# A change to a kernel

A Trainium2 kernel in raw Bass. Each change is traced through the code before it is run; then its result is given, and at the end why.

## The inputs

From the reference program:

~~~python
D_MODEL = 1024
BATCH = 1
SEQ = 1024
DEPTH = 2
CHUNK = 64
CONV_WIDTH = 512
CONV_GROUPS = 8
CONV_K = 3
RWKV_WIDTH = 512
RWKV_HEAD = 64
RWKV_HEADS = RWKV_WIDTH // RWKV_HEAD
D_DECAY_LORA = 64
D_AAA_LORA = 64
D_GATE_LORA = 128
A_COLS = 3 * CONV_WIDTH
RWKV_COLS = 3 * RWKV_WIDTH + D_DECAY_LORA + D_AAA_LORA + D_GATE_LORA
EVEN_IN_COLS = A_COLS + RWKV_COLS
EVEN_MIX_WIDTH = CONV_WIDTH + RWKV_WIDTH
N_HEADS = 16
N_KV_HEADS = 2
GROUP = N_HEADS // N_KV_HEADS
HEAD_DIM = 64
WINDOW = 128
WINDOW_CHUNKS = WINDOW // CHUNK
BAND = WINDOW_CHUNKS * CHUNK
QKV_COLS = (N_HEADS + 2 * N_KV_HEADS) * HEAD_DIM
D_FF = 4 * D_MODEL
EPS = 1e-6
LNX_EPS = 64e-5
NEG_INF = -1e30
N_EVEN = (DEPTH + 1) // 2
N_ODD = DEPTH // 2
kernel_name = "hybrid_conv_rwkv7_swa_sink_encoder"
_drawn_inputs = setup_inputs
def setup_inputs(seed: int = 0) -> dict:
    key = jax.random.key(seed)
    ks = jax.random.split(key, 32)
    nrm = lambda k, shape, scale: jax.random.normal(k, shape, jnp.float32) * scale
    d = D_MODEL
    return {
        "x": nrm(ks[0], (BATCH, SEQ, d), 1.0),
        "norm_mix": 1.0 + nrm(ks[1], (DEPTH, d), 0.02),
        "norm_mlp": 1.0 + nrm(ks[2], (DEPTH, d), 0.02),
        "mlp_up": nrm(ks[3], (DEPTH, d, D_FF), d ** -0.5),
        "mlp_down": nrm(ks[4], (DEPTH, D_FF, d), D_FF ** -0.5),
        "w_in_ab": nrm(ks[5], (N_EVEN, d, EVEN_IN_COLS), d ** -0.5),
        "conv_w": nrm(ks[6], (N_EVEN, CONV_K, CONV_WIDTH), CONV_K ** -0.5),
        "shift_mu": jax.random.uniform(ks[7], (N_EVEN, RWKV_COLS), jnp.float32),
        "w0": jax.random.uniform(ks[8], (N_EVEN, RWKV_WIDTH), jnp.float32, -3.0, 1.0),
        "w_decay2": nrm(ks[9], (N_EVEN, D_DECAY_LORA, RWKV_WIDTH), 0.5 * D_DECAY_LORA ** -0.5),
        "a0": nrm(ks[10], (N_EVEN, RWKV_WIDTH), 0.1),
        "w_aaa2": nrm(ks[11], (N_EVEN, D_AAA_LORA, RWKV_WIDTH), 0.5 * D_AAA_LORA ** -0.5),
        "w_gate2": nrm(ks[12], (N_EVEN, D_GATE_LORA, RWKV_WIDTH), D_GATE_LORA ** -0.5),
        "k_k": 0.85 + nrm(ks[13], (N_EVEN, RWKV_WIDTH), 0.05),
        "k_a": 1.0 + nrm(ks[14], (N_EVEN, RWKV_WIDTH), 0.05),
        "r_k": nrm(ks[15], (N_EVEN, RWKV_HEADS, RWKV_HEAD), 0.1),
        "lnx_w": 1.0 + nrm(ks[16], (N_EVEN, RWKV_WIDTH), 0.02),
        "lnx_b": nrm(ks[17], (N_EVEN, RWKV_WIDTH), 0.02),
        "w_out_ab": nrm(ks[18], (N_EVEN, EVEN_MIX_WIDTH, d), EVEN_MIX_WIDTH ** -0.5),
        "w_qkv": nrm(ks[19], (N_ODD, d, QKV_COLS), d ** -0.5),
        "q_gain": 1.0 + nrm(ks[20], (N_ODD, HEAD_DIM), 0.02),
        "k_gain": 1.0 + nrm(ks[21], (N_ODD, HEAD_DIM), 0.02),
        "sinks": nrm(ks[22], (N_ODD, N_HEADS), 0.5),
        "w_o": nrm(ks[23], (N_ODD, N_HEADS * HEAD_DIM, d), (N_HEADS * HEAD_DIM) ** -0.5),
    }
def setup_inputs(seed=0):
    import zlib
    import numpy as np
    out = dict(_drawn_inputs(seed))
    spreads = {}
    factors = {'w_decay2': 3.162,
     'a0': 3.376,
     'k_k': 8.0,
     'k_a': 3.184,
     'lnx_w': 8.0,
     'lnx_b': 8.0,
     'q_gain': 8.0,
     'k_gain': 8.0,
     'sinks': 4.662}
    for name, (base, spread) in spreads.items():
        noise = np.random.default_rng([zlib.crc32(name.encode()), seed]).standard_normal(out[name].shape)
        drawn = base * np.exp(spread * noise) if base else spread * noise
        out[name] = __import__('jax').numpy.asarray(drawn.astype(out[name].dtype))
    for name, factor in factors.items():
        out[name] = (out[name] * factor).astype(out[name].dtype)
    return out
~~~

## The kernel

This version passes the check below. Parts that the changes do not touch are left out, as marked.

~~~python
from contextlib import ExitStack
import numpy as np
import concourse.bass as bass
from concourse import mybir
from concourse.alu_op_type import AluOpType as ALU
ACT = mybir.ActivationFunctionType
AXX = mybir.AxisListType.X
F32 = mybir.dt.float32
F32R = mybir.dt.float32r
P = 128
D = 1024
S = 1024
KD = D // P
HALF = 512
NT = S // P
RH = 64
# ... lines 17 to 22 left out
WIN = 192
GF = 4
NG = 4096 // P // GF
C_ID, C_BLK, C_ONE, C_MU, C_MX, C_M0, C_RST, C_DIST = 0, 128, 256, 384, 640, 1408, 1536, 2048
C_END = C_DIST + 2 * WIN
V_MIX, V_MLP, V_MU, V_W0, V_A0, V_KK, V_KA, V_RK, V_LW, V_LB, V_CW, V_QG, V_KG = (
# ... lines 29 to 37 left out
def shape_constants():
    c = np.zeros((P, C_END), np.float32)
    i = np.arange(P)
    row, col = i[:, None], i[None, :]
# ... lines 42 to 56 left out
    first = seen & (key >= RH)
    c[:, C_DIST + WIN:C_END] = np.where(first, dist, np.float32(1e34))
    return c
def hybrid_trunk(nc, x, norm_mix, norm_mlp, mlp_up, mlp_down, w_in_ab, conv_w, shift_mu, w0,
# ... lines 61 to 64 left out
    def at(name, shape, kb, dt=F32):
        return nc.alloc_sbuf_tensor_at(name, [P] + shape, dt, offset=base + int(kb * 1024))
    X = at("residual", [KD, S], 0)
# ... lines 68 to 74 left out
    RKV = at("rkv", [12, S], 120)
    WA = at("decay_aaa_in", [S], 168)
    GL = at("gate_in", [S], 172)
# ... lines 78 to 80 left out
    CON = at("constants", [C_END], 189)
    LOR = at("lora_w", [3, 4 * P], 197)
    VT = at("vectors", [96], 203)
# ... lines 84 to 89 left out
    NR = at("key_norms", [2 * NP_], 188.84375)
    VR = at("group_norms", [2 * NP_], 188.875)
    RI = at("rms_inverse", [S], 203.5)
# ... lines 93 to 99 stand in the diff
    BK = at("b_k_dec", [2, 2, 4, P], 40)
    VC = at("v_chunk", [2, 4, P], 48)
    BON = at("bonus", [2, 4, P], 52)
# ... lines 103 to 112 left out
    SS = at("state", [4, P], 184)
# ... lines 114 to 131 left out
    with ExitStack() as ctx:
        PS = ctx.enter_context(nc.psum_tensor("ps", [P, 8, HALF], F32))
        def sem(name):
            return ctx.enter_context(nc.semaphore(name))
        w_load = [sem("w_load0"), sem("w_load1")]
        w_hi, w_lo = sem("w_hi_done"), sem("w_lo_done")
        acc_done = sem("acc_done")
        acc_free = [sem("acc_free0"), sem("acc_free1")]
        h_hi, h_lo = sem("h_hi_done"), sem("h_lo_done")
        const_in, late_in, x_in = sem("const_in"), sem("late_const_in"), [sem(f"x_in{j}") for j in range(4)]
        lora_zero, dist_in = sem("lora_pads_zero"), sem("distances_in")
        vec_t, vec_ok, eps_set = sem("vectors_transposed"), sem("vectors_ready"), sem("eps_set")
        pads_zero, conv_zero, shift_zero = sem("attn_pads_zero"), sem("conv_zero"), sem("shift_zero")
        x_tr, x_ev, x_gain = sem("x_transposed"), sem("x_evacuated"), sem("x_gained")
        block = ctx.enter_context(nc.Block())
        seq = {"act": sem("act_waited"), "pool": sem("pool_waited"), "dve": sem("dve_waited")}
        def waited(engine, name):
            engine.sem_inc(seq[name], 1)
        ident = CON[:, C_ID:C_ID + P]
        blk = CON[:, C_BLK:C_BLK + P]
        ones = CON[:, C_ONE:C_ONE + P]
        def vb(row, n=4, m=P):
# ... lines 154 to 156 left out
        def acc(a_slot, half=None):
# ... lines 158 to 161 left out
        win = w_in_ab[0].rearrange("(k p) n -> p k n", p=P)
# ... lines 163 to 167 left out
        def load_unit(sp, slot, u, src, k=8):
            sp.wait_ge(w_lo, u + 1)
            sp.dma_start(WR[:, slot].rearrange("p (k n) -> p k n", k=k), src).then_inc(w_load[slot], 16)
        def split_hi(act, slot, n, need):
            act.wait_ge(w_load[slot], 16 * n + 16)
            act.wait_ge(acc_done, need)
            nc.scalar.copy(WH[:, slot], WR[:, slot]).then_inc(w_hi, 1)
        def split_lo(dve, slot, u):
            dve.wait_ge(w_hi, u + 1)
            nc.vector.tensor_tensor(WL[:, slot], WR[:, slot], WH[:, slot].bitcast(F32),
                                    ALU.subtract).then_inc(w_lo, 1)
# ... lines 179 to 183 left out
        def load_mlp(sp, l):
            u0, _ = STAGE[f"mlp{l}"]
            with sp.Fori(0, NG) as g:
                for j in range(4):
                    load_unit(sp, j % 2, u0 + 8 * g + j, wup[l][:, :, bass.ds(g * 512 + j * P, P)])
                for d in range(4):
                    src = wdn[l][bass.ds(g, 1)].rearrange("a p k n -> p (a k) n")
                    load_unit(sp, d % 2, u0 + 8 * g + 4 + d, src[:, :, 256 * d:256 * d + 256], k=4)
        def product(t, slot, a_slot, a_half, u, nk, step, off, xh, xl, ready=None, order=None,
                    new_unit=True, between=None):
# ... lines 194 to 197 left out
            for n, k in enumerate(order):
# ... lines 199 to 204 left out
                for ww, xx in ((w_h, xh), (w_h, xl), (w_l, xh)):
                    first, last = n == 0 and ww is w_h and xx is xh, n == nk - 1 and ww is w_l
                    for half in range(2):
                        m = nc.tensor.matmul(acc(a_slot, half), ww,
                                             xx[:, k, half * HALF:(half + 1) * HALF],
                                             start=first, stop=last)
            m.then_inc(acc_done, 1)
        def dense_pe(t, name, units, order=None, loops=None):
            u0, a0_ = STAGE[name]
            fill = H_FILL[name]
            with t.Fori(0, units // 2) as i:
                for j in range(2):
# ... lines 217 to 226 stand in the diff
                            between=between if j == 0 else None)
                for m in range(8):
# ... lines 229 to 238 stand in the diff
        x_sq = sem("x_squared")
        NORMS = {"in": 0, "mlp0": 1, "qkv": 2, "mlp1": 3}
        def chunk_done(engine, name, k):
            a_next = STAGE[name][1] if name in STAGE else A_END
            engine.wait_ge(acc_free[k % 2], (a_next - 8 + k) // 2 + 2)
        def residual_done(engine, name):
            chunk_done(engine, name, KD - 1)
        def norm_pool(pool, name):
            base = 13 * (NORMS[name] - 1)
            TT = nc.gpsimd.tensor_tensor
            for k in range(KD - 1):
# ... lines 250 to 252 left out
                TT((ST1 if k else ST2)[:, 0:S], X[:, k], X[:, k], ALU.mult).then_inc(sq_pool, 1)
# ... lines 254 to 256 left out
        def norm_act(act, name, row):
            n, f = NORMS[name], H_FILL[name]
            act.wait_ge(acc_done, STAGE[name][1] + 2)
            for k in range(KD):
                chunk_done(act, name, k)
                nc.scalar.activation(Hh[:, k], X[:, k], ACT.Copy, scale=VT[:, row + k:row + k + 1]).then_inc(h_hi, 1)
                if k == 0:
                    chunk_done(act, name, KD - 1)
                    nc.scalar.activation(ST0[:, 0:S], X[:, KD - 1], ACT.Square).then_inc(sq_last, 1)
# ... lines 266 to 269 left out
        def rms_root(act, sums):
            nc.scalar.activation(RIV[:, 0:NT], sums, ACT.Sqrt, bias=VT[:, 90:91], scale=1.0 / D).then_inc(rms_done, 1)
        def rms_spread(act, n):
            act.wait_ge(rinv_tr, n + 1)
            nc.scalar.copy(RI[:, :], PS[:, 4:6, :].rearrange("p b n -> p (b n)")).then_inc(ri_done, 1)
# ... lines 275 to 305 left out
        def bank(n):
            return PS[:, n, :].rearrange("p (a m) -> p a m", m=P)
        def scale_out(dve, dst, slot):
            nc.vector.tensor_tensor(dst, acc2(slot), RI[:, :], ALU.mult).then_inc(acc_free[slot], 1)
        def h_lo_split(dve, f, k, src, pos=None):
            pos = k if pos is None else pos
            dve.wait_ge(h_hi, 8 * f + pos + 1)
            nc.vector.tensor_tensor(Hl[:, k], src, Hh[:, k].bitcast(F32), ALU.subtract).then_inc(h_lo, 1)
        relu_sq, act_hi = sem("relu_squared"), sem("mlp_hi_done")
        def mlp_act(act, l, g, last=False):
            u0, a0_ = STAGE[f"mlp{l}"]
            ag, n = a0_ + 12 * g, 4 * NG * l + 4 * g
            need = [None, ag + 2, ag + 3, ag + 4, ag + 5, ag + 6, ag + 8, ag + 10, ag + 13]
            for j in range(8):
                if not (last and j == 7):
                    split_hi(act, (j + 1) % 2, u0 // 2 + 4 * g + (j + 1) // 2, need[j + 1])
                if j < 4:
                    act.wait_ge(acc_free[j % 2], a0_ // 2 + 6 * g + j // 2 + 2)
                    nc.scalar.activation(ST1[:, 0:S], ST0[:, 0:S], ACT.Square).then_inc(relu_sq, 1)
                    act.wait_ge(relu_sq, n + j + 1)
                    nc.scalar.copy(ACh[:, j], ST1[:, 0:S]).then_inc(act_hi, 1)
        def mlp_dve(dve, l, g, last=False):
            u0, a0_ = STAGE[f"mlp{l}"]
            ag, n = a0_ + 12 * g, 4 * NG * l + 4 * g
            for j in range(8):
                if not (last and j == 7):
                    split_lo(dve, (j + 1) % 2, u0 + 8 * g + j + 1)
                if j < 4:
                    dve.wait_ge(acc_done, ag + j + 3)
# ... lines 335 to 339 left out
                else:
                    for m in (2 * (j - 4), 2 * (j - 4) + 1):
                        dve.wait_ge(acc_done, ag + 4 + m + 3)
# ... lines 343 to 349 left out
        def residual_dve(dve, name, units):
            u0, a0_ = STAGE[name]
            with dve.Fori(0, units // 2) as i:
                for j in range(2):
                    split_lo(dve, 1 - j, u0 + 2 * i + j + 1)
                    dve.wait_ge(acc_done, a0_ + 2 * i + j + 3)
                    xk = X[:, bass.ds(2 * i + j, 1), :]
                    nc.vector.tensor_tensor(xk, xk, acc2(j).unsqueeze(1), ALU.add).then_inc(acc_free[j], 1)
        conv_step, conv_done, ya_out = sem("conv_step"), sem("conv_done"), sem("ya_out")
        gl_free = sem("conv_output_left")
# ... lines 360 to 372 stand in the diff
            dve.wait_ge(conv_zero, 1)
            dve.wait_ge(ri_done, 1)
            with dve.Fori(0, 2) as i:
                for q in range(2):
                    for r in range(3):
                        j = 3 * q + r
                        split_lo(dve, (j + 1) % 2, 6 * i + j + 1)
                        dve.wait_ge(acc_done, 6 * i + j + 3)
# ... lines 381 to 387 left out
                    nc.vector.tensor_tensor(cu[:, 2:S + 2], ST1[:, 0:S], WA[:, :], ALU.mult).then_inc(conv_step, 1)
                    dve.wait_ge(conv_step, 4 * g + 1)
                    dve.wait_ge(gl_free, g + 1)
                    nc.vector.tensor_scalar(GL[:, :], cu[:, 2:S + 2], w[2], None, ALU.mult).then_inc(conv_step, 1)
                    for n in (1, 0):
                        dve.wait_ge(conv_step, 4 * g + 3 - n)
                        nc.vector.scalar_tensor_tensor(GL[:, :], cu[:, n:S + n], w[n], GL[:, :], ALU.mult,
                                                       ALU.add).then_inc(conv_step, 1)
                    dve.wait_ge(conv_step, 4 * g + 4)
                    nc.vector.tensor_tensor(GL[:, :], GL[:, :], ST0[:, 0:S], ALU.mult).then_inc(conv_done, 1)
            dve.wait_ge(conv_done, 5)
# ... lines 399 to 422 stand in the diff
            def __init__(self, name, steps):
                self.sem, self.steps, self.next = sem(name), steps, 0
            def done(self, instruction, step):
                assert self.steps[self.next] == step, (self.steps[self.next], step)
                self.next = (self.next + 1) % len(self.steps)
                instruction.then_inc(self.sem, 1)
            def wait(self, engine, chunk, step):
                engine.wait_ge(self.sem, len(self.steps) * chunk + (self.steps.index(step) + 1))
        two = (0, 1)
# ... lines 432 to 453 left out
        state_zero, ar_zero = sem("state_zero"), sem("a_r_pads_zero")
# ... lines 455 to 462 left out
        SQO = ZZ.rearrange("p (a m) -> p a m", m=P)
        def at_start(tile, n):
            return isinstance(tile, int) and tile < n
        def is_first(c):
            return at_start(c, 1)
# ... lines 468 to 475 left out
        def by_head(ap, cols):
            return (ap.rearrange("p a (g m) -> p (a g) m", m=RH), cols.unsqueeze(2).to_broadcast([P, 2 * NP_, RH]))
        def prep_pool_step(pool, e, s, place):
            TT = nc.gpsimd.tensor_tensor
            if place == HEAD[0]:
                if not is_first(e):
                    prep_pe.wait(pool, e - 1, "za")
# ... lines 483 to 488 stand in the diff
                prep_pool.done(TT(G1M[:, s], over(blk, 4), GS[:, s, 0].unsqueeze(2).to_broadcast([P, 4, P]),
                                  ALU.mult), "g1m")
            if place == 2:
                prep_dve.wait(pool, e, "k2")
                waited(pool, "pool")
# ... lines 494 to 526 left out
        def prep_act_step(act, e, s, place):
# ... lines 528 to 536 left out
            if place == 0:
# ... lines 538 to 540 left out
                prep_act.wait(act, e, "e1")
                prep_act.done(A(T3[:, :], T3[:, :], ACT.Exp, scale=KAPPA), "e2")
            if place == 1:
                prep_act.done(A(T4[:, :], T4[:, :], ACT.Exp, scale=-KAPPA), "e1x")
                prep_pe.wait(act, e, "n2")
                prep_act.done(A(NR[:, :], PS[:, 7, 0:2 * NP_], ACT.Sqrt), "nrm")
            if place == "root":
                prep_dve.wait(act, e, "rcp")
                dst, src = by_head(T6[:, :], NR[:, :])
# ... lines 550 to 556 stand in the diff
                    prep_act.done(nc.scalar.copy(ARP[rows, :, par], AR[rows, s]), f"pad{par}")
        def prep_dve_step(dve, e, s, place):
            V, TT, STT = prep_dve, nc.vector.tensor_tensor, nc.vector.scalar_tensor_tensor
            k = part(e, 4)
            if place == HEAD[0]:
                if not is_first(e):
# ... lines 563 to 630 left out
        def out_act_step(act, o, place):
            if place == 0:
                out_dve.wait(act, o, "d")
                waited(act, "act")
# ... lines 635 to 639 left out
            if place == "root":
                out_dve.wait(act, o, "rcp")
                dst, src = by_head(SQO, VR[:, :])
                out_act.done(nc.scalar.copy(dst, src), "spread")
        def out_pool_step(pool, o, place):
            oo = part(o, 4)
            if place == 4:
                out_dve.wait(pool, o, "m1")
                waited(pool, "pool")
                out_pool.done(nc.gpsimd.tensor_tensor(oo, oo, vb(V_LW), ALU.mult), "m2")
        def out_dve_step(dve, o, s, place):
            O, TT = out_dve, nc.vector.tensor_tensor
            oo = part(o, 4)
# ... lines 653 to 661 left out
            if place == (4, 1):
                out_pool.wait(dve, o, "m2")
                prep_pool.wait(dve, o, "lb")
                waited(dve, "dve")
                O.done(TT(oo, oo, BON[:, s], ALU.add), "m4")
            if place == (5, 0):
                O.wait(dve, o, "m4")
                out_pe.wait(dve, o, "gate")
                waited(dve, "dve")
                O.done(TT(part(o, 0), oo, bank(6), ALU.mult), "yb")
        def chunk_pe(t, c, s, prep, outp):
# ... lines 673 to 675 left out
            for q in range(4):
                for p in range(4):
                    src = (AR[:, s, p, 0], BK[:, s, 0, p], BK[:, s, 1, p], VC[:, s, p])[q]
# ... lines 679 to 893 left out
        def mixed_act(act, k):
# ... lines 895 to 898 left out
            nc.scalar.copy(Hh[:, k], mixed_source(k)).then_inc(h_hi, 1)
# ... lines 900 to 907 left out
        qk_sq, qk_ms, qk_sd, qk_rc, qk_ex, qk_tr, qk_norm = (
            sem("qk_squared"), sem("qk_mean_square"), sem("qk_root"), sem("qk_inverted"), sem("qk_expanded"),
            sem("qk_inverse_transposed"), sem("qk_normed"))
        k2_in, v_tr, v_tok = sem("k2_in"), sem("v_transposed"), sem("v_token_major")
# ... lines 912 to 948 left out
        def qkv_act(act):
            u0, a0_ = STAGE["qkv"]
            def inverse_root(n, slot):
                act.wait_ge(qk_norm, 3 if at_start(n, 2) and n == 1 else n + 1)
                nc.scalar.activation(SQB[slot], STB[slot], ACT.Square).then_inc(qk_sq, 1)
# ... lines 954 to 959 left out
            def step(j, slot, i, n):
                split_hi(act, slot, u0 // 2 + i + 1, a0_ + j + 3)
                if n is not None:
                    act.wait_ge(acc_free[slot], a0_ // 2 + i + 2)
# ... lines 964 to 973 left out
        def qkv_dve(dve):
            u0, a0_ = STAGE["qkv"]
            def stage(j, slot, n, dst):
                dve.wait_ge(acc_done, a0_ + j + 3)
# ... lines 978 to 995 left out
            for kv in two:
                rows = slice(RH * kv, RH * kv + RH)
# ... lines 998 to 1003 left out
            for n in (0, 1, 2):
                rows = 4 if n < 2 else 1
                nc.vector.tensor_copy(VTOK[:, 4 * n:4 * n + rows], bank((6, 7, 5)[n])[:, 0:rows]).then_inc(v_tok, 1)
# ... lines 1007 to 1009 left out
            with dve.Fori(0, 3) as i:
                stage(2 * i + 3, 1, 2 * i + 2, STB[1])
                split_lo(dve, 1, u0 + 2 * i + 5)
                norm(2 * i + 2, 1, q(2 * i + 1))
                stage(2 * i + 4, 0, 2 * i + 3, STB[0])
                split_lo(dve, 0, u0 + 2 * i + 6)
                norm(2 * i + 3, 0, q(2 * i + 2))
            stage(9, 1, 8, STB[1])
# ... lines 1018 to 1028 stand in the diff
        slopes = [2.0 ** (-8.0 * (h + 1) / NQ) for h in range(NQ)]
        def score_banks(g):
            return PS[:, 2 * (g % 2):2 * (g % 2) + 2, 0:2 * WIN]
        def q_tile(pool, tile, s):
            if not at_start(tile, 2):
                sc_pe.wait(pool, tile - 2, "sc3")
                waited(pool, "pool")
            q_pool.done(nc.gpsimd.tensor_copy(QST[:, s], Q[:, :, bass.ds(tile * P, P)]), "q")
        def v_tile(pool, tile, s):
            if not at_start(tile, 2):
                pv_pe.wait(pool, tile - 2, "pv")
                waited(pool, "pool")
            v_pool.done(nc.gpsimd.tensor_copy(VST[:, s], VTOK[:, bass.ds(tile, 2), :]), "v")
        def score_products(t, tile, s, g):
# ... lines 1043 to 1047 left out
                sc_dve.wait(t, tile - 1, f"b{g + 2}")
            for j in two:
                m = nc.tensor.matmul(score_banks(g)[:, j].rearrange("p (a m) -> p a m", a=2), QST[:, s, 2 * g + j],
# ... lines 1051 to 1057 stand in the diff
            if g > 0:
                pv_act.wait(t, tile, f"e{g - 1}")
                pv_dve.wait(t, tile, f"e{g - 1}")
            for j in range(4):
                m = nc.tensor.transpose(bank(4)[:, j], PP[:, s, 4 * g + j, 0:P], ident)
# ... lines 1063 to 1066 left out
        def value_products(t, tile, s):
            pv_act.wait(t, tile, "e3")
            pv_dve.wait(t, tile, "e3")
# ... lines 1070 to 1091 left out
        def round_dve(dve, new, old, s):
            o = 1 - s
            first = C_DIST + WIN if at_start(new, 1) else C_DIST
            dist = CON[:, first:first + WIN]
            for g in range(4):
# ... lines 1097 to 1112 left out
                if old is not None:
                    if g == 0:
                        sc_act.wait(dve, old, "sink")
                        pv_dve.done(nc.vector.tensor_tensor(STA[:, o, 4], STA[:, o, 4], STA[:, o, 5], ALU.add), "den")
                        pv_dve.wait(dve, old, "den")
                        pv_dve.done(nc.vector.reciprocal(STA[:, o, 4], STA[:, o, 4]), "rcp")
# ... lines 1119 to 1125 stand in the diff
            if new is not None:
                sc_dve.wait(dve, new, "neg3")
                sc_dve.done(nc.vector.tensor_tensor(STA[:, s, 3], SNK[:, :], STA[:, s, 2], ALU.add), "sink")
# ... lines 1129 to 1135 left out
        def round_act(act, new, old, s):
# ... lines 1137 to 1149 left out
            if old is not None:
                pv_pe.wait(act, old, "pv")
                waited(act, "act")
                for kv in range(NKV):
                    pv_act.done(nc.scalar.copy(Q[:, 4 * kv:4 * kv + 4, bass.ds(old * P, P)], bank(6 + kv)), f"o{kv}")
        def round_pool(pool, new, old, s):
            o = 1 - s
            if new is not None and not (isinstance(new, int) and new == NT - 1):
# ... lines 1158 to 1164 stand in the diff
                        ALU.mult), f"p{g}")
            if new is not None:
                v_tile(pool, new, s)
# ... lines 1168 to 1176 left out
        def attn_split(eng, act):
            for k in range(KD):
                if act:
                    if k == 0:
                        pv_act.wait(eng, NT - 1, "o1")
# ... lines 1182 to 1212 stand in the diff
                        load_unit(sp, (3 * q + r) % 2, 6 * i + 3 * q + r,
                                  win[:, :, bass.ds(i * 256 + (512 * r + P * q), P)])
            sp.dma_start(CON[:, C_MU:C_DIST], consts[:, C_MU:C_DIST]).then_inc(late_in, 16)
            sp.wait_ge(lora_zero, 1)
            sp.dma_start(LOR[0:RH, 0], w_decay2[0]).then_inc(late_in, 16)
# ... lines 1218 to 1226 stand in the diff
            u0 = STAGE["qkv"][0]
            sp.wait_ge(w_lo, STAGE["mlp0"][0] + 1)
            sp.dma_start(CON[:, C_DIST:], consts[:, C_DIST:]).then_inc(dist_in, 16)
            for j in two:
                load_unit(sp, j, u0 + j, wqkv[:, :, S + P * j:S + P * j + P])
            with sp.Fori(0, 4) as i:
                for j in two:
# ... lines 1234 to 1249 stand in the diff
            nc.gpsimd.memset(VT[:, 90:91], EPS).then_inc(eps_set, 1)
            nc.gpsimd.memset(VT[:, 91:92], LNX_EPS).then_inc(eps_set, 1)
            nc.gpsimd.memset(LOR[:, 0:2], 0.0).then_inc(lora_zero, 1)
            xin = x[0].rearrange("(t p) (k n) -> t p k n", p=P, n=P)
            for tile in range(NT):
                if tile >= 4:
                    pool.wait_ge(x_tr, 2 + tile - 3)
                    pool.wait_ge(x_sq, tile - 3)
                pool.dma_start(XIN[:, tile % 4], xin[tile]).then_inc(x_in[tile % 4], 16)
            for g in range(4):
                pool.wait_ge(conv_done, g + 2)
                pool.dma_start(ya_dram[g], GL[:, :]).then_inc(ya_out, 16)
                pool.wait_ge(ya_out, 16 * g + 16)
                pool.sem_inc(gl_free, 1)
# ... lines 1264 to 1271 stand in the diff
            recurrence(pool, chunk_pool, prep_pool_step, out_pool_step, before_last=ya_read)
            norm_pool(pool, "mlp0")
            residual_done(pool, "mlp0")
# ... lines 1275 to 1286 left out
            pool.wait_ge(ptb_zero, 1)
            attention(pool, round_pool)
# ... lines 1289 to 1303 stand in the diff
                    split_hi(act, 0, 0, 1)
            act.wait_ge(eps_set, 2)
# ... lines 1306 to 1316 left out
            norm_act(act, "qkv", V_MIX + KD)
# ... lines 1318 to 1320 left out
            residual_act(act, "wo", 8)
            norm_act(act, "mlp1", V_MLP + KD)
# ... lines 1323 to 1339 stand in the diff
                t.wait_ge(x_in[tile % 4], 16 * (tile // 4) + 16)
                t.wait_ge(x_ev, tile + 1)
                for k in range(KD):
                    m = nc.tensor.transpose(x_banks(tile)[:, k], XIN[:, tile % 4, k], ident)
                m.then_inc(x_tr, 1)
# ... lines 1345 to 1355 left out
            t.wait_ge(k2_in, 32)
            score_products(t, 0, 0, 0)
# ... lines 1358 to 1377 stand in the diff
            dve.sem_inc(qk_norm, 2)
            dve.wait_ge(vec_t, 1)
            nc.vector.tensor_copy(VT[:, 0:V_ROWS], PS[:, 7, 0:V_ROWS]).then_inc(vec_ok, 1)
            dve.wait_ge(vec_ok, 1)
            nc.vector.tensor_scalar(VT[:, V_QS:V_QS + 1], VT[:, V_QG:V_QG + 1], float(RH) ** -0.5, None,
                                    ALU.mult).then_inc(vec_ok, 1)
            dve.wait_ge(vec_ok, 2)
            for tile in range(NT + 1):
                if tile < NT:
                    dve.wait_ge(x_ev, tile + 3)
                    if tile >= 2:
                        dve.wait_ge(h_lo, tile - 1)
                    nc.vector.tensor_tensor(GX[tile % 2], X[:, :, tile * P:tile * P + P], vb(V_MIX, KD), ALU.mult).then_inc(x_gain, 1)
                if tile == NT:
                    split_lo(dve, 0, 0)
                if tile:
                    dve.wait_ge(h_hi, tile)
                    cols = slice((tile - 1) * P, tile * P)
# ... lines 1396 to 1415 left out
            residual_dve(dve, "wo", 8)
            norm_dve(dve, "mlp1", V_MLP + KD)
# ... lines 1418 to 1430 stand in the diff
def kernel(**inputs):
    import concourse.bacc as bacc
    from concourse.bass_utils import run_bass_kernel_spmd
# ... lines 1434 to 1443 left out
~~~

## The check

Each version is built for the chip and then run in the instruction-level simulator with its race detector on. The run must end, and the outputs must be finite and agree with the reference within bounds. A version can fail by a data race, a semaphore race, a deadlock, NaN or inf, wrong values, a read of memory that it has not written, or a refusal by the build. The simulator fills memory that was never written with NaN and refuses most reads of bytes that still belong to an earlier tile.

## Change 1, to the kernel above

~~~diff
--- before.py
+++ after.py
@@ -93,7 +93,6 @@
     SSQ = at("sum_squares", [NT], 188.625)
     RIV = at("rms_inverse_tokens", [2 * NT], 188.6875)
     XIN = at("x_in_tile", [4, KD, P], 120)
-    XT8 = at("x_tile", [2, KD, P], 32)
     VROW = at("vector_rows", [P], 136)
     AR = at("a_r_dec", [2, 4, 2, P], 32)
     ARP = at("a_r_zero_padded", [4, 2, 2, P], 96)
@@ -217,10 +216,18 @@
                     product(t, j, j, a0_ // 2 + i, u0 + 2 * i + j, 8, P, 0, Hh, Hl,
                             ready=(h_lo, 8 * fill) if j == 0 else None, order=order)
         act_lo = sem("mlp_lo_done")
+        out_tr, out_st, out_dma = sem("out_transposed"), sem("out_staged"), [sem("out_dma0"), sem("out_dma1")]
+        def out_transposes(t, k):
+            chunk_done(t, "end", k)
+            t.wait_ge(out_st, k + 1)
+            for tile in range(NT):
+                m = nc.tensor.transpose(bank(4 + 2 * (k % 2) + tile // 4)[:, tile % 4],
+                                        X[:, k, tile * P:tile * P + P], ident)
+            m.then_inc(out_tr, 1)
         acc_banks67 = PS[:, 6:8, :].rearrange("p b n -> p (b n)")
         def mlp_pe(t, l):
             u0, a0_ = STAGE[f"mlp{l}"]
-            def group(g, between):
+            def group(g, between, after=None):
                 for j in range(4):
                     product(t, j % 2, j % 2, a0_ // 2 + 6 * g + j // 2, u0 + 8 * g + j, 8, P, 0,
                             Hh, Hl, ready=(h_lo, 8 * H_FILL[f"mlp{l}"]) if j == 0 else None,
@@ -229,10 +236,14 @@
                     product(t, m // 2 % 2, m % 2, a0_ // 2 + 6 * g + 2 + m // 2, u0 + 8 * g + 4 + m // 2,
                             GF, 256, P * (m % 2), ACh, ACl,
                             ready=(act_lo, 4 * NG * l + 4 * g + 1) if m == 0 else None,
-                            new_unit=m % 2 == 0)
+                            new_unit=m % 2 == 0,
+                            between={2: lambda m=m: after(t, m - 1)} if after and m else None)
             group(0, norm_between(t, f"mlp{l}"))
-            with t.Fori(1, NG) as g:
+            with t.Fori(1, NG - l) as g:
                 group(g, None)
+            if l == 1:
+                group(NG - 1, None, out_transposes)
+                out_transposes(t, KD - 1)
         sq_pool, sq_last, ss_add = sem("squares_pool"), sem("last_square"), sem("squares_added")
         ss_tok, rms_done, rinv_done = sem("sum_squares_tokens"), sem("rms_done"), sem("rms_inverted")
         rinv_tr, ri_done = sem("rms_inverse_transposed"), sem("rms_inverse_ready")
@@ -360,13 +371,16 @@
         shift_diff, shift_done = sem("shift_diff"), sem("shift_done")
         lora_act = sem("lora_inputs_activated")
         def in_act(act):
-            with act.Fori(0, 12) as i:
-                for j in range(2):
-                    split_hi(act, 1 - j, i + j, 2 * i + j + 2)
-            split_hi(act, 1, 12, 26)
-            act.wait_ge(shift_done, 2 + 14)
+            def splits(first, end):
+                with act.Fori(first, end) as i:
+                    for j in range(2):
+                        split_hi(act, 1 - j, i + j, 2 * i + j + 2)
+            splits(0, 7)
+            act.wait_ge(shift_done, 2 + 2)
             nc.scalar.activation(WA[0:RH, :], WA[0:RH, :], ACT.Tanh).then_inc(lora_act, 1)
             nc.scalar.activation(GL[:, :], GL[:, :], ACT.Sigmoid).then_inc(lora_act, 1)
+            splits(7, 12)
+            split_hi(act, 1, 12, 26)
         def in_dve(dve):
             dve.wait_ge(h_lo, NT)
             nc.vector.memset(ST2[:, 0:2], 0.0).then_inc(conv_zero, 1)
@@ -399,24 +413,30 @@
             nc.vector.memset(ST0[:, 0:1], 0.0).then_inc(shift_zero, 1)
             nc.vector.memset(ST1[:, 0:1], 0.0).then_inc(shift_zero, 1)
             dve.wait_ge(shift_zero, 2)
-            with dve.Fori(0, 6) as i:
+            split_lo(dve, 1, 13)
+            dve.wait_ge(gl_free, 5)
+            shift(dve, 0, 12, 0, 6, WA[:, :].unsqueeze(1))
+            split_lo(dve, 0, 14)
+            shift(dve, 1, 13, 1, 6, GL[:, :].unsqueeze(1))
+            def rkv_shift(i, j):
+                shift(dve, 2 * i + (2 + j), 2 * i + j, j, i + 7, RKV[:, bass.ds(2 * i + j, 1), :])
+            with dve.Fori(0, 5) as i:
                 for j in range(2):
-                    split_lo(dve, 1 - j, 12 + 2 * i + j + 1)
-                    shift(dve, 2 * i + j, j, 6 + i, RKV[:, bass.ds(2 * i + j, 1), :])
+                    split_lo(dve, 1 - j, 2 * i + (15 + j))
+                    rkv_shift(i, j)
             split_lo(dve, 1, 25)
-            dve.wait_ge(gl_free, 5)
-            shift(dve, 12, 0, 12, WA[:, :].unsqueeze(1))
-            shift(dve, 13, 1, 12, GL[:, :].unsqueeze(1))
-        def shift(dve, n, slot, half, dst):
+            for j in range(2):
+                rkv_shift(5, j)
+        def shift(dve, n, m, slot, half, dst):
             st = (ST0, ST1)[slot]
-            dve.wait_ge(acc_done, 2 * half + slot + 3)
+            dve.wait_ge(acc_done, 2 * half + (slot + 3))
             dve.wait_ge(shift_done, n + 1)
             scale_out(dve, st[:, 1:S + 1], slot)
             dve.wait_ge(acc_free[slot], half + 2)
             nc.vector.tensor_tensor(dst, st[:, 0:S].unsqueeze(1), st[:, 1:S + 1].unsqueeze(1), ALU.subtract)\
                 .then_inc(shift_diff, 1)
             dve.wait_ge(shift_diff, n + 1)
-            mu = VT[:, bass.ds(V_MU + n, 1)]
+            mu = VT[:, bass.ds(V_MU + m, 1)]
             nc.vector.scalar_tensor_tensor(dst, dst, mu, st[:, 1:S + 1].unsqueeze(1), ALU.mult, ALU.add)\
                 .then_inc(shift_done, 1)
         class Track:
@@ -483,6 +503,10 @@
                     waited(pool, "pool")
                 prep_pool.done(nc.gpsimd.tensor_copy(WAG[:, :], WA[:, bass.ds(e * P, P)]), "wag")
             if place == 0:
+                if is_first(e):
+                    pool.wait_ge(shift_done, 2 + 14)
+                    nc.gpsimd.memset(ARP[:, :, :, :], 0.0).then_inc(ar_zero, 1)
+                    pool.wait_ge(ar_zero, 1)
                 prep_pool.done(nc.gpsimd.tensor_copy(VC[:, s], part(e, 8)), "vc")
             if place == 1:
                 prep_act.wait(pool, e, "e1")
@@ -550,7 +574,9 @@
                 prep_act.done(nc.scalar.copy(dst, src), "spread")
             if place == 5:
                 prep_dve.wait(act, e, "a_dec")
-                if not is_first(e):
+                if is_first(e):
+                    act.wait_ge(ar_zero, 1)
+                else:
                     solve_pe.wait(act, e - 1, "p2_1")
                 for par in two:
                     rows = slice(RH * par, RH * par + RH)
@@ -1018,11 +1044,11 @@
             norm(8, 1, Q[:, 7])
         q_pool = Track("q_tile_copied", ["q"])
         v_pool = Track("v_tile_copied", ["v"])
-        p_pool = Track("probs_pool", ["p1", "p3"])
+        p_pool = Track("probs_pool", ["p1", "p2", "p3"])
         sc_pe = Track("score_pe", [f"sc{g}" for g in range(4)])
         pv_pe = Track("value_pe", [f"t{w}{g}" for g in range(4) for w in "ab"] + ["pv"])
         sc_dve = Track("score_dve", [f"{w}{g}" for g in range(4) for w in ("b", "max", "neg")] + ["sink"])
-        pv_dve = Track("value_dve", ["den", "rcp", "p0", "e0", "e1", "p2", "e2", "e3"])
+        pv_dve = Track("value_dve", ["den", "rcp", "p0", "e0", "e1", "e2", "e3"])
         sc_act = Track("score_act", [f"e{g}" for g in range(4)] + ["sink"])
         pv_act = Track("value_act", [f"e{g}" for g in range(4)] + ["o0", "o1"])
         ptb_zero, nsnk_ok = sem("probs_rest_zero"), sem("minus_sinks_ready")
@@ -1051,7 +1077,7 @@
                                      K2[:, g // 2, :, bass.ds(tile * P, WIN)], start=True, stop=True)
             sc_pe.done(m, f"sc{g}")
         def probs_transposes(t, tile, s, g):
-            if g % 2:
+            if g:
                 p_pool.wait(t, tile, f"p{g}")
             else:
                 pv_dve.wait(t, tile, f"p{g}")
@@ -1119,7 +1145,7 @@
                         pv_dve.wait(dve, old, "rcp")
                     else:
                         rest_copy(dve, old, g - 1)
-                    if g % 2 == 0:
+                    if g == 0:
                         pv_dve.done(nc.vector.tensor_tensor(
                             PP[:, o, hs], PP[:, o, hs], STA[:, o, 4, hs].unsqueeze(2).to_broadcast([P, 4, WIN]),
                             ALU.mult), f"p{g}")
@@ -1158,7 +1184,7 @@
                 q_tile(pool, new + 1, o)
             if old is not None:
                 pv_dve.wait(pool, old, "rcp")
-                for g in (1, 3):
+                for g in (1, 2, 3):
                     hs = slice(4 * g, 4 * g + 4)
                     p_pool.done(nc.gpsimd.tensor_tensor(
                         PP[:, o, hs], PP[:, o, hs], STA[:, o, 4, hs].unsqueeze(2).to_broadcast([P, 4, WIN]),
@@ -1182,31 +1208,27 @@
                     nc.scalar.copy(Hh[:, k], Q[:, k]).then_inc(h_hi, 1)
                 else:
                     h_lo_split(eng, 4, k, Q[:, k])
-        out_tr, out_ev, out_st, out_dma = (sem("out_transposed"), sem("out_evacuated"), sem("out_staged"),
-                                           [sem("out_dma0"), sem("out_dma1")])
-        OT = at("out_tile", [2, KD, P], 64)
+        OT = at("out_chunk", [2, NT, P], 32)
         GX = [b[:, 0:S].rearrange("p (k n) -> p k n", k=KD) for b in (ST1, ST2)]
         def x_banks(tile):
             return PS[:, 2 * (tile % 2):2 * (tile % 2) + 2, :].rearrange("p b (k n) -> p (b k) n", n=P)
+        PARAMETER_ROWS = [(V_MIX, norm_mix.rearrange("l (k p) -> (l k) p", p=P)),
+                (V_MLP, norm_mlp.rearrange("l (k p) -> (l k) p", p=P)),
+                (V_MU, shift_mu.rearrange("l (k p) -> (l k) p", p=P)),
+                (V_W0, w0.rearrange("l (k p) -> (l k) p", p=P)),
+                (V_A0, a0.rearrange("l (k p) -> (l k) p", p=P)),
+                (V_KK, k_k.rearrange("l (k p) -> (l k) p", p=P)),
+                (V_KA, k_a.rearrange("l (k p) -> (l k) p", p=P)),
+                (V_RK, r_k.rearrange("l (k h) n -> (l k) (h n)", h=2)),
+                (V_LW, lnx_w.rearrange("l (k p) -> (l k) p", p=P)),
+                (V_LB, lnx_b.rearrange("l (k p) -> (l k) p", p=P)),
+                (V_CW, conv_w.rearrange("l j (k p) -> (l j k) p", p=P))]
         @block.sync
         def _(sp):
             sp.dma_start(CON[:, 0:C_MU], consts[:, 0:C_MU]).then_inc(const_in, 16)
-            rows = [(V_MIX, norm_mix.rearrange("l (k p) -> (l k) p", p=P)),
-                    (V_MLP, norm_mlp.rearrange("l (k p) -> (l k) p", p=P)),
-                    (V_MU, shift_mu.rearrange("l (k p) -> (l k) p", p=P)),
-                    (V_W0, w0.rearrange("l (k p) -> (l k) p", p=P)),
-                    (V_A0, a0.rearrange("l (k p) -> (l k) p", p=P)),
-                    (V_KK, k_k.rearrange("l (k p) -> (l k) p", p=P)),
-                    (V_KA, k_a.rearrange("l (k p) -> (l k) p", p=P)),
-                    (V_RK, r_k.rearrange("l (k h) n -> (l k) (h n)", h=2)),
-                    (V_LW, lnx_w.rearrange("l (k p) -> (l k) p", p=P)),
-                    (V_LB, lnx_b.rearrange("l (k p) -> (l k) p", p=P)),
-                    (V_CW, conv_w.rearrange("l j (k p) -> (l j k) p", p=P))]
+            rows = PARAMETER_ROWS[0:7]
             for row, src in rows:
                 sp.dma_start(VROW[row:row + src.shape[0], :], src).then_inc(const_in, 16)
-            for half in two:
-                sp.dma_start(VROW[V_QG:V_QG + 1, RH * half:RH * half + RH], q_gain).then_inc(const_in, 16)
-                sp.dma_start(VROW[V_KG:V_KG + 1, RH * half:RH * half + RH], k_gain).then_inc(const_in, 16)
             with sp.Fori(0, 2) as i:
                 for q in range(2):
                     for r in range(3):
@@ -1218,9 +1240,11 @@
             sp.dma_start(LOR[RH:P, 1], w_aaa2[0]).then_inc(late_in, 16)
             sp.dma_start(LOR[:, 2], w_gate2[0]).then_inc(late_in, 16)
             sp.dma_start(SNK[:, :], sinks.to_broadcast([P, NQ])).then_inc(late_in, 16)
-            with sp.Fori(0, 7) as i:
+            for j in two:
+                load_unit(sp, j, 12 + j, win[:, :, 3072 + P * j:3072 + P * j + P])
+            with sp.Fori(0, 6) as i:
                 for j in two:
-                    load_unit(sp, j, 12 + 2 * i + j, win[:, :, bass.ds(i * 256 + (1536 + P * j), P)])
+                    load_unit(sp, j, 14 + 2 * i + j, win[:, :, bass.ds(i * 256 + (1536 + P * j), P)])
             solve_pe.wait(sp, NT - 1, "p2_1")
             load_stage(sp, "out", wout, 8)
             load_mlp(sp, 0)
@@ -1234,16 +1258,16 @@
                     load_unit(sp, j, u0 + 2 + 2 * i + j, wqkv[:, :, bass.ds((2 * i + j) * P, P)])
             load_stage(sp, "wo", wo, 8)
             load_mlp(sp, 1)
-            oo = out[0].rearrange("(t p) (k n) -> t p k n", p=P, n=P)
+            oo = out[0].rearrange("(t p) (k n) -> k p t n", p=P, n=P)
             for j in two:
                 sp.sem_inc(out_dma[j], 16)
-            with sp.Fori(0, NT // 2) as i:
+            with sp.Fori(0, KD // 2) as i:
                 for j in two:
-                    sp.wait_ge(out_ev, 2 * i + j + 3)
-                    sp.dma_start(oo[bass.ds(2 * i + j, 1)].rearrange("a p k n -> p (a k) n"), OT[:, j])\
+                    sp.wait_ge(out_st, 2 * i + (j + 3))
+                    sp.dma_start(oo[bass.ds(2 * i + j, 1)].rearrange("a p t n -> p (a t) n"), OT[:, j])\
                         .then_inc(out_dma[j], 16)
             for j in two:
-                sp.wait_ge(out_dma[j], 16 * (NT // 2 + 1))
+                sp.wait_ge(out_dma[j], 16 * (KD // 2 + 1))
         @block.gpsimd
         def _(pool):
             pool.sem_inc(gl_free, 1)
@@ -1264,8 +1288,6 @@
             pool.wait_ge(lora_act, 2)
             pool.wait_ge(late_in, 16 * N_LATE)
             nc.gpsimd.memset(SS[:, :], 0.0).then_inc(state_zero, 1)
-            nc.gpsimd.memset(ARP[:, :, :, :], 0.0).then_inc(ar_zero, 1)
-            pool.wait_ge(ar_zero, 1)
             def ya_read():
                 prep_pool.wait(pool, NT - 1, "vc")
                 pool.dma_start(RKV[:, 8:12], ya_dram.rearrange("g p n -> p g n")).then_inc(ya_back, 16)
@@ -1289,15 +1311,19 @@
             norm_pool(pool, "mlp1")
         @block.scalar
         def _(act):
+            for row, src in PARAMETER_ROWS[7:]:
+                act.dma_start(VROW[row:row + src.shape[0], :], src).then_inc(const_in, 16)
+            for half in two:
+                act.dma_start(VROW[V_QG:V_QG + 1, RH * half:RH * half + RH], q_gain).then_inc(const_in, 16)
+                act.dma_start(VROW[V_KG:V_KG + 1, RH * half:RH * half + RH], k_gain).then_inc(const_in, 16)
             for tile in range(NT):
-                act.wait_ge(x_in[tile % 4], 16 * (tile // 4) + 16)
+                cols = slice(tile * P, tile * P + P)
+                act.wait_ge(x_tr, tile + 3)
+                nc.scalar.copy(X[:, :, cols], x_banks(tile)).then_inc(x_ev, 1)
                 if tile:
                     act.wait_ge(x_sq, tile)
                 nc.scalar.activation(ST0[:, 0:S], XIN[:, tile % 4], ACT.Square, accum_out=SSQ[:, tile:tile + 1])\
                     .then_inc(x_sq, 1)
-                cols = slice(tile * P, tile * P + P)
-                act.wait_ge(x_tr, tile + 3)
-                nc.scalar.copy(X[:, :, cols], x_banks(tile)).then_inc(x_ev, 1)
                 act.wait_ge(x_gain, tile + 1)
                 nc.scalar.copy(Hh[:, :, cols], GX[tile % 2]).then_inc(h_hi, 1)
                 if tile == NT - 2:
@@ -1323,17 +1349,16 @@
             with act.Fori(0, NG - 1) as g:
                 mlp_act(act, 1, g)
             mlp_act(act, 1, NG - 1, last=True)
-            residual_done(act, "end")
-            with act.Fori(0, NT // 2) as i:
+            with act.Fori(0, KD // 2) as i:
                 for j in two:
-                    act.wait_ge(out_tr, 2 * i + j + 1)
-                    waited(act, "act")
-                    nc.scalar.copy(XT8[:, j], X[:, :, bass.ds(i * 256 + j * P, P)]).then_inc(out_st, 1)
+                    act.wait_ge(out_tr, 2 * i + (j + 1))
+                    act.wait_ge(out_dma[j], 16 * i + 16)
+                    nc.scalar.copy(OT[:, j].rearrange("p t n -> p (t n)"),
+                                   PS[:, 4 + 2 * j:6 + 2 * j, :].rearrange("p b n -> p (b n)")).then_inc(out_st, 1)
         @block.tensor
         def _(t):
             t.sem_inc(acc_done, 2)
             t.sem_inc(x_tr, 2)
-            t.sem_inc(out_tr, 2)
             t.wait_ge(const_in, 16 * N_EARLY)
             nc.tensor.transpose(PS[:, 7, 0:V_ROWS], VROW[0:V_ROWS, :], ident[0:V_ROWS, 0:V_ROWS]).then_inc(vec_t, 1)
             for tile in range(NT):
@@ -1358,20 +1383,13 @@
             attention(t, round_pe)
             dense_pe(t, "wo", 8)
             mlp_pe(t, 1)
-            with t.Fori(0, NT // 2) as i:
-                for j in two:
-                    t.wait_ge(out_st, 2 * i + j + 1)
-                    t.wait_ge(out_ev, 2 * i + j + 1)
-                    for k in range(KD):
-                        m = nc.tensor.transpose(bank(2 * j + k // 4)[:, k % 4], XT8[:, j, k], ident)
-                    m.then_inc(out_tr, 1)
         @block.vector
         def _(dve):
             dve.sem_inc(w_lo, 2)
             for j in two:
                 dve.sem_inc(acc_free[j], 1)
             dve.sem_inc(x_ev, 2)
-            dve.sem_inc(out_ev, 2)
+            dve.sem_inc(out_st, 2)
             dve.sem_inc(conv_done, 1)
             dve.sem_inc(shift_done, 2)
             dve.sem_inc(act_lo, 1)
@@ -1418,13 +1436,6 @@
             with dve.Fori(0, NG - 1) as g:
                 mlp_dve(dve, 1, g)
             mlp_dve(dve, 1, NG - 1, last=True)
-            with dve.Fori(0, NT // 2) as i:
-                for j in two:
-                    dve.wait_ge(out_tr, 2 * i + j + 3)
-                    dve.wait_ge(out_dma[j], 16 * i + 16)
-                    for q in two:
-                        m = nc.vector.tensor_copy(OT[:, j, 4 * q:4 * q + 4], bank(2 * j + q))
-                    m.then_inc(out_ev, 1)
 _INS = ["x", "norm_mix", "norm_mlp", "mlp_up", "mlp_down", "w_in_ab", "conv_w", "shift_mu", "w0", "w_decay2",
         "a0", "w_aaa2", "w_gate2", "k_k", "k_a", "r_k", "lnx_w", "lnx_b", "w_out_ab", "w_qkv", "q_gain",
         "k_gain", "sinks", "w_o"]
~~~

### Trace

1. The diff, hunk by hunk.
- `XT8` is removed.
- New `out_transposes` on PE uses banks 4..7 with `out_tr` and `out_st`. `mlp_pe` calls it inside products of the last group of layer 1.
- `in_act`: Tanh/Sigmoid of `WA`, `GL` move after seven split pairs and wait for `shift_done` 4.
- `in_dve`/`shift`: units 12, 13 are now decay and gate; `m` is split from `n`.
- `prep_pool_step`: the `ARP` memset moves here behind `shift_done` 16. ACT waits `ar_zero`.
- Attention: `p2` moves from DVE to Pool.
- `OT` moves to 32 KiB and becomes per chunk; `out_ev` goes.
- SP/ACT: parameter-row DMAs are divided between the queues.
- SP: input load order and the output loop change.
- Pool: the early `ARP` memset goes, the `SS` memset stays.
- ACT start: copy before Square. Tails of ACT, PE and DVE are rewritten.

2. Parameter rows. SP issues CON plus 7 rows, ACT issues 4 rows plus 4 gain pieces: 16 DMAs, as before, all on `const_in`, waited only at the full total by PE. Destinations are disjoint. The printed total is unchanged.

3. Start of ACT. The wait `x_tr >= tile + 3` (start 2) means the transposes of `tile` are done, and PE had waited `x_in` before them. Square then reads landed `XIN` bytes. Pool refills a slot after both `x_tr` and `x_sq`. Closed.

4. Input units. SP loads unit 12 from column 3072 and unit 13 from 3200, matching 1536 + 1536 and the next 128. Unit 14 + 2i + j reads 1536 + 256i + 128j; the last is unit 25 at column 2944. DVE splits 13, 14, then 15..24, then 25. Shift n=0: `acc_done` 15, `acc_free[0]` 8 = 1 + 6 + 1. Middle i=2, j=1: n=7, half=9, unit 19, `acc_done` 22, correct. Last n=13, m=11, half=12, `acc_done` 28. `shift_done >= n + 1` means shift n-2 is complete. Mu rows 12, 13 go to WA, GL and 0..11 to RKV. Counts hold.

5. ACT there. `splits(0, 7)` makes units 1..14, so `w_hi` reaches 15, enough for DVE's split of unit 14 and shift of 13. `shift_done` 4 then lets Tanh and Sigmoid run. `gl_free` 5 comes from Pool after four conv outputs, which depends on nothing later. No cycle.

6. `lora_act` has another consumer. Before, it implied `shift_done` 16; now only 4, so units 14..25 may still be in progress. Pool runs
`pool.wait_ge(lora_act, 2)`, `pool.wait_ge(late_in, 16 * N_LATE)`, `nc.gpsimd.memset(SS[:, :], 0.0)`.
The `late_in` DMAs precede unit 12's load in SP's queue and never wait for the later shifts. The `ARP` memset got its own `shift_done` 16 wait; `SS` did not. Does `SS` share bytes with something the shifts use?

7. `SS` is 4 * 128 * 4 = 2048 bytes at 184, thus [184, 186) KiB. The ST offsets are in omitted lines, so the room left is worked out from printed sizes. X takes 0..32. `Hh` and `Hl` (8 * 1024 * 4 each) and WR, WH, WL (2 * 4 KiB each) need 64 + 24 = 88 KiB, exactly 32..120. RKV takes 120..168, WA 168..172, GL 172..176. SSQ, RIV, NR and VR occupy 188.625 up, CON begins at 189, LOR at 197, VT at 203, RI is 203.5..207.5, and the Trainium skill puts about 208 KiB usable. All these are live around the shifts. What remains for `ST0` and `ST1` is 176..188.625. Each needs at least S+1 columns = 4100 bytes, since `scale_out` writes `st[:, 1:S + 1]`. Two need 8200 bytes; 176..184 holds 8192, and above 186 only 2.625 KiB remain. So one of the two must touch [184, 186), in any order of placement.

8. Does anything order the accesses? DVE writes and reads both ST tiles for units 14..25. Its waits are on `w_hi`, `acc_done`, `shift_done`, `acc_free`, `shift_diff`; none is on `state_zero`. Pool waits for none of DVE's later increments before the memset. The Trainium skill's overview says engines run in parallel and synchronise only through semaphores. The memset and the shifts of units 14..25 are therefore unordered, on shared bytes. DVE can also overwrite zeros that the state needs. The `shift_done` 16 wait sits in `prep_pool_step` place 0, after the memset in Pool's order. The suspicion stands as a data race.

9. `ARP` itself: the memset follows `shift_done` 16, so all splits of the input weights read `WR` first; ACT waits `ar_zero` before the pad copies. Closed. `WAG` is written before that wait; its offset is omitted, so nothing is decided.

10. Attention: `p_pool` steps p1, p2, p3 match Pool's loop; PE waits `p_pool` for every g > 0; `pv_dve` drops only "p2". Pool's operands are SBUF only. Closed.

11. Tail. Chunk k copy raises `out_st` to k + 3, and transposes k wait k + 1, hence for copy k-2. ACT's copies come only after `mlp_act(act, 1, NG - 1, last=True)`. In it j=6 splits unit 7 with `need[7]` = ag + 10. The count before the group is ag + 2, after four ups and m=0..3 it is ag + 10. So ACT waits for product m=3. Inside product m=3, `between` calls `after(t, 2)`, which waits `out_st >= 3`, hence copy 0.

12. Is there an escape? `m.then_inc(acc_done, 1)` in `product` comes after its loop, so the hook at 2 precedes it. `out_st` gets only 2 from DVE and the copies. ACT is in order, so copy 0 cannot pass the split. PE waits for ACT and ACT for PE: a second fault, a deadlock in the last MLP group.

13. `OT` at 32..40 overlays `Hh`, but PE's last ups precede the first transposes; DMA reuse waits `out_dma[j]`. Pattern `k p t n` matches chunk-major output. Closed.

14. Ranking. Both faults hold on every schedule. The unordered `SS` memset is reached in the input stage, far before the final MLP group, and a race detector would report it there. The hang in layer 1 would stop the run if the overlap were absent. The forecast is the data race first, with the deadlock as the alternative.

Verdict before the run: it fails with a data race (chance of passing: 2 in 100).

### Result

The version failed with a data race.

~~~text
RaceCondition: Single-core race (core 0)
WRITE(stage1_61) without proper synchronization with prior op WRITE(state_94) which is Pool instruction #20, but this WRITE is only synchronized with Pool instructions through #7.
Prior Instruction I-532 :  PL Memset wait:S[late_const_in]>=80 out=[dt.float32@state_94_set:[[512, 128], [1, 512]]] mode=Const constant=0  update:S[state_zero]++1
Current Instruction I-8368 : DVE TensorTensor wait:S[shift_done]>=R[DVE_tmp_8365] out=[dt.float32@stage1_61_set+1:[[1028, 128], [1, 1024]]] in=[dt.float32@ps_set+1024:[[4096, 128], [1, 1024]], dt.float32@rms_inverse_74_set:[[1024, 128], [1, 1024]]] op=AluOpType.mult  update:S[acc_free1]++1
~~~

## Trying a fix

Steps 6 to 8 found it: Pool #20 zeroes `state_94` while DVE I-8368 writes `stage1_61`. Pool needs `shift_done` 16; waiting before the memset also covers `WAG`. Steps 11 and 12 found a hang behind it: chunk 2's transposes must follow product m=3.

~~~diff
--- before.py
+++ after.py
@@ -238,5 +238,5 @@
                             ready=(act_lo, 4 * NG * l + 4 * g + 1) if m == 0 else None,
                             new_unit=m % 2 == 0,
-                            between={2: lambda m=m: after(t, m - 1)} if after and m else None)
+                            between={2: lambda m=m: after(t, m - 2)} if after and m > 1 else None)
             group(0, norm_between(t, f"mlp{l}"))
             with t.Fori(1, NG - l) as g:
@@ -244,4 +244,5 @@
             if l == 1:
                 group(NG - 1, None, out_transposes)
+                out_transposes(t, KD - 2)
                 out_transposes(t, KD - 1)
         sq_pool, sq_last, ss_add = sem("squares_pool"), sem("last_square"), sem("squares_added")
@@ -1288,4 +1289,5 @@
             pool.wait_ge(lora_act, 2)
             pool.wait_ge(late_in, 16 * N_LATE)
+            pool.wait_ge(shift_done, 2 + 14)
             nc.gpsimd.memset(SS[:, :], 0.0).then_inc(state_zero, 1)
             def ya_read():
~~~

DVE raises `shift_done` to 16 without waiting for Pool's later work, so the memset follows the last shift and no cycle forms. In the last group chunks 0 to 5 now go in products 2 to 7, and 6 and 7 after them. Chunk 2 waits for copy 0 only after `acc_done` reaches ag + 10, which frees ACT's last split. The remaining risk is an ACT or PE overlap in left-out lines, formerly ordered by ACT's own wait; a pass is likelier than not. Chance of passing: 77 in 100.

The patched version passed the check.

The run confirms that the patched order has no reported race or hang; it was not run on a chip. The memset wait cures the race but orders more than the reported race needs: Pool's `WAG` copy now waits for the shifts too, and the offset of `WAG` is left out, so the printed code does not show that it must. The `shift_done` wait in `prep_pool_step` is now redundant. No run tested the hook hunk alone. "must follow product m=3" is too strong: copying chunk 0 before ACT's j=6 split would also serve.

## Why change 1 failed

The deciding rule, from the Trainium skill's overview, is that engines run in parallel and only semaphores order them. Before the change `lora_act` 2 stood for all fourteen shifts, which protected the memset. For the tail, an engine must not wait for an increment that can come only after a signal which that engine gives after the wait. A chip would be harmed (not run): later shifts can put staged values into the zeroed state, or the memset can wipe staged columns.

The trace in hindsight. The forecast was right, with the real cause. Steps 6 to 8 decided it. Step 7 inferred the stage and weight placement from left-out lines; the message settles the overlap. Step 7 also calls all the listed buffers live around the shifts, but the printed uses of `NR` and `VR` come later, in the recurrence. Its result stands, because [186, 189) KiB is too small for a stage tile even without them. Step 2 speaks of a "printed total", but the value of `N_EARLY` is not printed; only the count of 16 DMAs can be recounted. Steps 11 and 12 rest on the left-out loop body that calls `between`. Its deadlock was not run alone, since the race came first, but it recounts correctly from the printed waits. The patched version lacks it, because the hook of product m=4, not m=3, now transposes chunk 2.

To carry over. When a change lowers the wait in front of a semaphore increment, list every instruction behind that semaphore, see which relied on the old higher count, and check by byte range whether each one overlaps buffers still in use.
